# A change to a kernel

A Trainium2 kernel in raw Bass. Each change is traced through the code before it is run; then its result is given, and at the end why.

## The inputs

From the reference program:

~~~python
D_MODEL = 1024
BATCH = 1
SEQ = 512
DEPTH = 1
CHUNK = 128
N_SGU_GROUPS = 8
SGU_WIDTH = D_MODEL
SGU_GROUP_DIM = SGU_WIDTH // N_SGU_GROUPS
N_HEADS = 8
HEAD_DIM = 128
ATTN_WIDTH = N_HEADS * HEAD_DIM
Q_BLOCK = 128
D_FF = -(-8 * D_MODEL // (3 * 256)) * 256
EPS = 1e-6
_IN_SIZES = (SGU_WIDTH, SGU_WIDTH, ATTN_WIDTH, ATTN_WIDTH, ATTN_WIDTH, D_MODEL, D_MODEL, N_HEADS)
IN_WIDTH = sum(_IN_SIZES)
IN_SPLITS = tuple(int(s) for s in np.cumsum(_IN_SIZES)[:-1])
SC_WIDTH = D_MODEL // 4
SC_GROUPS = 4
SC_KERNEL = 3
SB_HEAD_DIM = 64
SB_HEADS = (D_MODEL // 4) // SB_HEAD_DIM
SB_WIDTH = SB_HEADS * SB_HEAD_DIM
SB_BLOCK = 128
SSM_INNER = D_MODEL // 2
SSM_HEAD_DIM = 64
SSM_HEADS = SSM_INNER // SSM_HEAD_DIM
SSM_GROUPS = 2
SSM_STATE = 64
SSM_CONV = 4
SSM_CHUNK = 256
SSM_CONV_DIM = SSM_INNER + 2 * SSM_GROUPS * SSM_STATE
N_BRANCH = 3
FFN_HIDDEN = -(-8 * D_MODEL // (3 * 256)) * 256
NORM_EPS = 1e-6
N_MOD = 6
IN_PROJ = sum(PROJ_SIZES)
def setup_inputs(seed=0):
    out = dict(first_inputs(seed))
    for name, value in second_inputs(seed + 1).items():
        if name != "x":
            out[name + "_2"] = value
    return out
def setup_inputs(seed=0):
    import zlib
    import numpy as np
    out = dict(_drawn_inputs(seed))
    spreads = {}
    factors = {'g_post_mix_2': 3.342,
     'g_pre_ffn_2': 2.841,
     'g_post_ffn_2': 3.59,
     'ssm_conv_b_2': 8.0,
     'ssm_a_log_2': 4.113,
     'ssm_d_2': 7.059,
     'ssm_norm_w_2': 8.0}
    for name, (base, spread) in spreads.items():
        noise = np.random.default_rng([zlib.crc32(name.encode()), seed]).standard_normal(out[name].shape)
        drawn = base * np.exp(spread * noise) if base else spread * noise
        out[name] = __import__('jax').numpy.asarray(drawn.astype(out[name].dtype))
    for name, factor in factors.items():
        out[name] = (out[name] * factor).astype(out[name].dtype)
    return out
~~~

## The kernel

This version passes the check below. Parts that the changes do not touch are left out, as marked.

~~~python
from contextlib import ExitStack
import numpy as np
import concourse.bass as bass
from concourse import mybir
F32 = mybir.dt.float32
F32R = mybir.dt.float32r
ALU = mybir.AluOpType
ACT = mybir.ActivationFunctionType
AX_X = mybir.AxisListType.X
P = 128
TOK = 512
NT = TOK // P
D = 1024
KD = D // P
FF = 2816
KF = FF // P
HEADS = 8
# ... lines 18 to 23 left out
SSM_HD = 64
CONV_K, SHORT_K = 4, 3
PAD = CONV_K
# ... lines 27 to 33 left out
    units, first = [], {}
# ... lines 35 to 37 left out
        first[stage] = len(units)
# ... lines 39 to 56 left out
UNITS, FIRST = lay_out_stream()
# ... lines 58 to 62 left out
STILL = Pace()
# ... lines 64 to 72 left out
def build(nc, a, out):
    with ExitStack() as ctx:
        base = 16512
        def at(name, kb, shape, dt=F32):
            return nc.alloc_sbuf_tensor_at(name, shape, dt, offset=base + int(kb * KB))
# ... lines 78 to 88 left out
        A = 96
# ... lines 90 to 109 left out
        act_hi = at("act_hi", A + 0, [P, KF, TOK], F32R)
        act_lo = at("act_lo", A + 44, [P, KF, TOK], F32R)
# ... lines 112 to 114 left out
        sc_lo = at("sc_lo", A + 12, [P, 2, TOK], F32R)
        ssm_hi = at("ssm_hi", A + 16, [P, 4, TOK], F32R)
# ... lines 117 to 123 stand in the diff
        sp_lo = at("sp_lo", A + 40, [P, 1280], F32R)
        conv_tmp = at("conv_tmp", A + 13, [P, TOK])
# ... lines 126 to 136 stand in the diff
        m2_lo = at("m2_lo", A + 56, [P, KD, TOK], F32R)
        sig = at("sig", A + 72, [P, 6, TOK])
        m2_tmp = at("m2_tmp", A + 84, [P, 2, TOK])
        M = 184
        ident_r = at("ident", M, [P, P], F32R)
        ident = ident_r[:].bitcast(F32)
        ones = at("ones", M + 0.5, [P, P])
        mask_qk = at("mask_qk", M + 1, [P, P], F32R)
        mask_st = at("mask_st", M + 1.5, [P, P], F32R)
# ... lines 146 to 151 left out
        mod_acc = at("mod_acc", M + 8.5, [P, 2, 512])
# ... lines 153 to 168 left out
        gain_4 = small("gain_4", KD)
        sgu_g = small("sgu_g", KD)
        bias_f = small("bias_f", 1)
        bias_dt = small("bias_dt", 1)
# ... lines 173 to 176 left out
        shift_col = [small(f"shift{n}", KD) for n in (1, 2)]
# ... lines 178 to 180 left out
        d_col = small("d_col", 4)
# ... lines 182 to 198 left out
        nacs_col = small("nacs_col", NT * HEADS)
        assert base + places[0] * KB <= 229344, places
        bank = ctx.enter_context(nc.psum_tensor("bank", [P, 8, 512], F32))
        def sems(*names):
            return [sem(n) for n in names]
# ... lines 204 to 210 left out
        x_again, wf_split = sems("x_again", "wf_split")
        x_loaded = sems(*(f"x_loaded{t}" for t in range(NT)))
        y_squared, x_squared, y_root, x_root, ln_root = sems("y_squared", "x_squared", "y_root", "x_root", "ln_root")
        xn_a_ready, xn_b_ready, tr_ready = sems("xn_a_ready", "xn_b_ready", "tr_ready")
        h_hi_done, h_lo_done, stats_done, var_ready = sems("h_hi_done", "h_lo_done", "stats_done", "var_ready")
        gain_in, x_added, stored, sq_shifted = sems("gain_in", "x_added", "stored", "sq_shifted")
        c_ready, mod_zero, mod_b_in, mod_summed = sems("c_ready", "mod_zero", "mod_b_in", "mod_summed")
        mod_w_in = sems("mod_w_in0", "mod_w_in1")
        mod_read, mod_out = sems("mod_read", "mod_out")
        row_mm, row_lin, row_ln, row_ready, rows_turned, cols_ready = sems(
            "row_mm", "row_lin", "row_ln", "row_ready", "rows_turned", "cols_ready")
        rows_split = sem("rows_split")
        score_ready, max_ready, prob_ready, prob_scaled = sems("score_ready", "max_ready", "prob_ready", "prob_scaled")
        pt_ready, pt_copied, pv_done, head_out, gated_b = sems("pt_ready", "pt_copied", "pv_done", "head_out", "gated_b")
        wsp_tr, wsp_done, v_normed, sgu_ready = sems("wsp_tr", "wsp_done", "v_normed", "sgu_ready")
        merged, merged_hi, merged_lo = sems("merged", "merged_hi", "merged_lo")
        act_hi_done, act_lo_done = sems("act_hi_done", "act_lo_done")
        pads_zero, conv_even, conv_odd, silu_x, z_silu = sems("pads_zero", "conv_even", "conv_odd", "silu_x", "z_silu")
# ... lines 229 to 236 stand in the diff
        m2_ready, m2_hi_done, m2_lo_done = sems("m2_ready", "m2_hi_done", "m2_lo_done")
        def wait(eng, s, value):
            if not isinstance(value, int) or value > 0:
                eng.wait_ge(s, value)
        def wait_used(eng, n, pace=STILL):
            if n < 0:
                assert pace is STILL
                return
            kind, value = UNITS[n]["used"]
            if kind == "full":
                wait(eng, acc_full, value + pace.by(4 * pace.rounds))
            else:
                wait(eng, mid_used, value + pace.by(pace.mids))
        def wait_full(eng, n, b, pace=STILL):
            wait(eng, acc_full, UNITS[n]["full"] + b + 1 + pace.by(4 * pace.rounds))
        def wait_emptied(eng, n, b, pace=STILL):
            u = UNITS[n]
            wait(eng, emptied[2 * u["half"] + b], u["round"] + 1 + pace.by(pace.rounds))
        def ktiles(t, k, width):
            return t[:, :].rearrange("p (k c) -> p k c", c=width)[:, 0:k, :]
        class Chain:
            def __init__(self, eng, s):
                self.eng, self.sem, self.count, self.turn, self.each = eng, s, 0, None, 0
            def then(self, ins):
                self.count += 1
                ins.then_inc(self.sem, 1)
                self.wait()
            def wait(self):
                v = self.count if self.turn is None else self.count + self.turn * self.each
                self.eng.wait_ge(self.sem, v)
# ... lines 267 to 272 left out
        n_out, n_up, n_dn = FIRST["out"], FIRST["up"], FIRST["down"]
        n_qk2, n_v2, n_x, n_z, n_sc = (FIRST[s] for s in ("sbqk", "sbv", "xbc", "z", "sc"))
        n_mg, n_out2, n_up2, n_dn2 = FIRST["merge"], FIRST["out2"], FIRST["up2"], FIRST["down2"]
        WIDTH = [TOK - P * j for j in range(NT)]
        START = [sum(WIDTH[:j]) for j in range(NT)]
        ATT_TASKS = [(h, i) for h in range(HEADS) for i in range(NT)]
        SB_TASKS = [(h, j) for h in range(SB_HEADS) for j in reversed(range(NT))]
        SSD_TASKS = [(h, j) for h in range(HEADS) for j in range(NT)]
# ... lines 281 to 445 left out
        def _(gp):
# ... lines 447 to 485 left out
            def mod_pair(pair):
                for which, chunk in enumerate(MOD_PAIRS[pair]):
                    m, col = 2 * pair + which, 512 * chunk
                    acc = mod_acc[:, which, :]
                    wait(gp, mod_read, pair)
                    gp.memset(acc, 0.0).then_inc(mod_zero, 1)
                    gp.wait_ge(mod_zero, m + 1)
                    gp.dma_start(mod_acc[0:1, which, :], a["mod_b_2"][:, col:col + 512]).then_inc(mod_b_in, 16)
                    for k in range(KD):
                        s, step = k % 2, KD * m + k
                        for ahead in ([0, 1] if k == 0 else [k + 1] if k + 1 < KD else []):
                            gp.dma_start(mod_raw[:, ahead % 2, :], mod_w[ahead, :, col:col + 512]).then_inc(mod_w_in[ahead % 2], 16)
                        gp.wait_ge(mod_w_in[s], 16 * (step // 2 + 1))
                        then(gp.tensor_scalar(mod_raw[:, s, :], mod_raw[:, s, :], c_silu[:, k:k + 1], None, ALU.mult))
                        if k == 0:
                            gp.wait_ge(mod_b_in, 16 * (m + 1))
                        ins = gp.tensor_tensor(acc, acc, mod_raw[:, s, :], ALU.add)
                        if k + 1 < KD:
                            then(ins)
                        else:
                            ins.then_inc(mod_summed, 1)
                            gp.wait_ge(mod_summed, m + 1)
# ... lines 508 to 515 left out
            for t in range(NT):
                gp.wait_ge(var_ready, t + 1)
                var = mean_var[:, 2 * t + 1:2 * t + 2]
                then(gp.tensor_scalar(var, var, EPS, None, ALU.add))
                gp.tensor_tensor(inv_rms[:, t:t + 1], var, power[:], ALU.pow).then_inc(ln_root, 1)
# ... lines 521 to 526 stand in the diff
                wait_emptied(gp, n_x + c // 2, 1)
                for k in reversed(range(CONV_K)):
                    o = PAD - (CONV_K - 1) + k
                    x, w = xbc_raw[:, c, o:o + TOK], conv_w[:, 6 * k + c:6 * k + c + 1]
                    if k == CONV_K - 1:
                        then(gp.tensor_scalar(xs_t[:, c, :], x, w, conv_b[:, c:c + 1], ALU.mult, ALU.add))
                        continue
                    then(gp.tensor_scalar(conv_tmp[:], x, w, None, ALU.mult))
                    ins = gp.tensor_tensor(xs_t[:, c, :], xs_t[:, c, :], conv_tmp[:], ALU.add)
                    if k > 0:
                        then(ins)
# ... lines 538 to 547 stand in the diff
            post_norm(2)
            mod_pair(5)
        @block.scalar
        def _(act):
            then = Chain(act, act_chain).then
            def split(n, pace=STILL, part=None):
                if n >= len(UNITS):
                    return
                u = UNITS[n]
                s, size = u["slot"], 512 * u["kt"]
                wait(act, raw_in[s], u["raw"] + pace.by(pace.raw[s]))
                wait_used(act, n - 2, pace)
                cols = slice(0, size) if part is None else slice(size // 2 * part, size // 2 * (part + 1))
                ins = act.copy(w_hi[s][:, cols], raw[s][:, cols])
                if part != 0:
                    ins.then_inc(hi_done, 1)
# ... lines 564 to 570 left out
            def hi_part(c, gain, shift, k, g):
# ... lines 572 to 574 left out
                scale, src, dst = gain[:, k:k + 1], turned(k, g), h_hi[:, k, token_half(g)]
# ... lines 576 to 584 left out
            def post_norm(k, n0, units, xn, gain, shift):
# ... lines 586 to 597 left out
                for what, t in steps(ACT_LAST if k == 3 else ACT_STEPS):
                    if what == "q":
                        square_bank(1, t)
                    elif what == "e":
                        act.wait_ge(y_squared, 8 * k + NT + t + 1)
                        act.wait_ge(sq_shifted, 1)
                        act.activation(rms_y[:, t:t + 1], sq_y[:, NT + t:NT + t + 1], ACT.Sqrt,
                                       bias=sq_y[:, t:t + 1]).then_inc(y_root, 1)
# ... lines 606 to 626 left out
            def take(n, b, dst, pace=STILL, func=ACT.Copy, scale=1.0):
                wait_full(act, n, b, pace)
                act.activation(dst, bank[:, 2 * UNITS[n]["half"] + b, :], func, scale=scale).then_inc(
                    emptied[2 * UNITS[n]["half"] + b], 1)
# ... lines 631 to 683 left out
            with act.Fori(0, 2) as i:
                pace = pair_pace(i)
                for j in range(2):
                    split(n_k + j + 1, pace)
                    dst = k_t[:, bass.ds(4 * i + 2 * j, 1), :]
# ... lines 689 to 734 left out
            for s in range(len(SB_TASKS) + 1):
# ... lines 736 to 747 left out
                if s > 0:
                    w = WIDTH[SB_TASKS[s - 1][1]]
                    act.wait_ge(e_ready, s)
                    wait(act, av_done, s - 2)
                    act.activation(att[:, (s - 1) % 2, 0:w], bank[:, 4 + (s - 1) % 2, 0:w], ACT.Exp).then_inc(att_ready, 1)
# ... lines 753 to 758 left out
            for hp in range(2):
                act.wait_ge(av_done, 8 * (hp + 1))
                act.copy(sb_hi[:, hp, :], bank[:, 6 + hp, :]).then_inc(sb_hi_done, 1)
            act.preload_act_table(ACT.Silu)
            for c in range(6):
                act.wait_ge(conv_odd if c % 2 else conv_even, c // 2 + 1)
                act.activation(xs_t[:, c, :], xs_t[:, c, :], ACT.Silu).then_inc(silu_x, 1)
            for c in range(4):
                wait_emptied(act, n_z + c // 2, c % 2)
# ... lines 768 to 789 stand in the diff
                for f in range(2):
                    take(n, f, sig[:, 2 * g + f, :], pace, ACT.Sigmoid)
            def merged_hi_parts(pair, p, pace):
                for f in range(2):
                    act.wait_ge(m2_ready, 2 * pair + f + 1 + pace.by(2))
                    act.copy(m2_hi[:, bass.ds(2 * p + (2 * pair + f), 1), :].rearrange("p a n -> p (a n)"),
                             m2_tmp[:, f, :]).then_inc(m2_hi_done, 1)
            split(n_mg + 1)
            gate_pair(n_mg, 0, STILL)
            for c in range(2):
                act.wait_ge(short_done, c + 1)
                act.copy(sc_hi[:, c, :], sc_raw[:, 4 + c, PAD:PAD + TOK]).then_inc(sc_hi_done, 1)
# ... lines 802 to 804 left out
            for c in range(4):
                act.wait_ge(y_normed, c + 1)
                act.copy(ssm_hi[:, c, :], y_ssm[:, c, :]).then_inc(ssm_hi_done, 1)
# ... lines 808 to 821 left out
        def _(dve):
            chain = Chain(dve, dve_chain)
            then = chain.then
            def split(n, pace=STILL, part=None):
                if n >= len(UNITS):
                    return
                u = UNITS[n]
                s, size = u["slot"], 512 * u["kt"]
                wait(dve, hi_done, n + 1 + pace.by(pace.units))
                cols = slice(0, size) if part is None else slice(size // 2 * part, size // 2 * (part + 1))
                ins = dve.tensor_tensor(w_lo[s][:, cols], raw[s][:, cols], w_hi[s][:, cols].bitcast(F32), ALU.subtract)
                if part != 0:
                    ins.then_inc(lo_done, 1)
            def take(n, b, dst, pace=STILL):
                wait_full(dve, n, b, pace)
                dve.tensor_copy(dst, bank[:, 2 * UNITS[n]["half"] + b, :]).then_inc(emptied[2 * UNITS[n]["half"] + b], 1)
# ... lines 838 to 842 left out
            def lo_part(c, gain, shift, k, g):
                src, hi, lo = turned(k, g), h_hi[:, k, token_half(g)].bitcast(F32), h_lo[:, k, token_half(g)]
# ... lines 845 to 864 left out
            def post_norm(k, n0, units, old, xn, gain, shift):
# ... lines 866 to 870 left out
                wait(dve, gain_in, 16 * k)
                for j in range(units):
                    split(n0 + j + 1)
                    if k >= 2 and j == 0:
                        mod_gate(k + 2, k, 4 if k == 2 else 6)
# ... lines 876 to 881 stand in the diff
                    split(n0 + units + j + 1)
                for what, t in steps(DVE_LAST if k == 3 else DVE_STEPS):
                    if what == "m":
                        gain_bank(1, t)
                    elif what == "x":
# ... lines 887 to 895 left out
                        for half in range(2):
                            was = strips(old[:, t, HALVES[half]]) if k == 0 else x_part(t, half)
                            dve.scalar_tensor_tensor(x_part(t, half), y_part(k, t, half), inv_rms[:, t:t + 1], was,
                                                     ALU.mult, ALU.add).then_inc(x_added, 1)
# ... lines 900 to 925 left out
            def hidden(n0, which):
                def tile(n, m_hi, m_lo, j, pace):
                    wait_emptied(dve, n, 0, pace)
                    wait_full(dve, n, 1, pace)
                    wait(dve, lo_done, n + 2 + pace.by(pace.units))
                    up = 2 * UNITS[n]["half"] + 1
                    dve.tensor_tensor(bank[:, 4 + j, :], bank[:, up, :], silu_t[:, j, :], ALU.mult).then_inc(emptied[up], 1)
                    dve.wait_ge(act_hi_done, KF * which + (n - n0) + 1 + pace.by(2))
                    dve.tensor_tensor(m_lo, bank[:, 4 + j, :], m_hi.bitcast(F32), ALU.subtract).then_inc(act_lo_done, 1)
# ... lines 935 to 937 left out
                with dve.Fori(0, KF // 2 - 1) as i:
                    pace = pair_pace(i)
                    for j in range(2):
                        n, m = n0 + 2 + j, bass.ds(2 * i + (j + 2), 1)
                        split(n + 1, pace)
# ... lines 943 to 952 stand in the diff
                dve.wait_ge(mod_read, pair + 1)
                dve.tensor_tensor(gain_row[:, 0:512], gain_row[:, 0:512], bank[:, b, :], ALU.mult)
                dve.tensor_tensor(gain_row[:, 512:1024], gain_row[:, 512:1024], bank[:, b + 1, :], ALU.mult).then_inc(mod_out, 1)
            def split_rows(src, dst):
                then(dve.tensor_scalar(dst[:], h_hi[:, 0, :].bitcast(F32), 0.0, None, ALU.mult))
                then(dve.tensor_copy(dst[0:HEADS, :], src))
                dve.tensor_tensor(dst[32:32 + HEADS, :], src, dst[0:HEADS, :].bitcast(F32), ALU.subtract).then_inc(rows_split, 1)
            for what, t in steps(DVE_HEAD):
                if what == "n":
                    dve.wait_ge(x_root, t + 1)
                    for cols, ready in zip(HALVES, (xn_a_ready, xn_b_ready)):
                        dve.tensor_scalar(xn_1[:, t, cols], x_in[:, t, cols], inv_rms[:, t:t + 1], None, ALU.mult).then_inc(ready, 1)
# ... lines 965 to 986 left out
            ra, rb = row_a[0:HEADS, :], row_b[0:HEADS, :]
# ... lines 988 to 1027 left out
            for t in range(NT):
                dve.wait_ge(ln_root, t + 1)
                dve.tensor_scalar(v_sgu[:, t, :], v_sgu[:, t, :], mean_var[:, 2 * t:2 * t + 1], inv_rms[:, t:t + 1],
                                  ALU.subtract, ALU.mult).then_inc(v_normed, 1)
            dve.wait_ge(gated_b, KD)
            for f in range(KD):
# ... lines 1034 to 1037 left out
                wait(dve, merged_hi, f - 1)
                then(dve.scalar_tensor_tensor(
                    m.rearrange("p (c t) -> p c t", t=P), bank[:, 4 + f % 2, :].rearrange("p (c t) -> p c t", t=P),
                    sgu_g[:, f:f + 1], b_sp[:, f, :].unsqueeze(1).broadcast_to([P, NT, P]), ALU.mult, ALU.add))
                wait_emptied(dve, n, f % 2)
                then(dve.tensor_tensor(m, m, u_act[:, f % 2, :], ALU.mult))
                then(dve.scalar_tensor_tensor(m, gates[:, f, :], 1.0, m, ALU.add, ALU.mult))
                dve.tensor_tensor(m, m, q_t[:, f, :], ALU.add).then_inc(merged, 1)
                dve.wait_ge(merged_hi, f + 1)
                dve.scalar_tensor_tensor(mrg_lo[:, f, :], m, 0.5, mrg_hi[:, f, :].bitcast(F32), ALU.mult,
                                         ALU.subtract).then_inc(merged_lo, 1)
# ... lines 1049 to 1055 stand in the diff
                    split(n_qk2 + j + 1)
                if j == 0:
                    wait_full(dve, n_qk2, 1)
                    b = 2 * UNITS[n_qk2]["half"] + 1
# ... lines 1060 to 1074 stand in the diff
            dve.tensor_tensor_scan(rb, rb, rb, 0.0, ALU.add, ALU.bypass).then_inc(row_ready, 1)
            split(n_x + 1)
            dve.wait_ge(pads_zero, 1)
            def convolve(c, k):
                o = PAD - (CONV_K - 1) + k
                x, w, out_c = xbc_raw[:, c, o:o + TOK], conv_w[:, 6 * k + c:6 * k + c + 1], xs_t[:, c, :]
# ... lines 1081 to 1085 left out
                else:
                    dve.scalar_tensor_tensor(out_c, x, w, out_c, ALU.mult, ALU.add).then_inc(conv_even, 1)
            for s in range(len(SB_TASKS) + 2):
# ... lines 1089 to 1103 left out
                for q in SB_QUARTERS[s - 1] if 0 < s <= len(SB_TASKS) else []:
                    m = q // 4
                    if q % 4 == 3:
                        take(n_x + m, 1, xbc_raw[:, 2 * m + 1, PAD:PAD + TOK] if m < 3 else z_t[:, 2 * m - 5, :])
                        split(n_x + m + 2, part=0)
            for hp in range(2):
                dve.wait_ge(sb_hi_done, hp + 1)
                dve.tensor_tensor(sb_lo[:, hp, :], bank[:, 6 + hp, :], sb_hi[:, hp, :].bitcast(F32), ALU.subtract).then_inc(sb_lo_done, 1)
            dve.wait_ge(rows_turned, 1)
            dve.tensor_copy(dt_col[:], bank[:, 5, 0:NT * HEADS])
            dve.tensor_scalar(nacs_col[:], bank[:, 5, NT * HEADS:2 * NT * HEADS], -1.0, None, ALU.mult).then_inc(cols_ready, 1)
            dve.wait_ge(av_done, len(SB_TASKS))
# ... lines 1116 to 1155 stand in the diff
            wait_emptied(dve, n_sc + 1, 1)
            wait_emptied(dve, n_sc + 2, 0)
            wait_emptied(dve, n_sc + 2, 1)
            wait_emptied(dve, n_sc, 0)
            wait_emptied(dve, n_sc, 1)
            for c in range(2):
                p_, o_ = sc_raw[:, 2 + c, :], sc_raw[:, 4 + c, PAD:PAD + TOK]
# ... lines 1163 to 1166 left out
                dve.tensor_tensor(o_, o_, sc_raw[:, c, PAD:PAD + TOK], ALU.mult).then_inc(short_done, 1)
            for c in range(2):
                dve.wait_ge(sc_hi_done, c + 1)
                dve.tensor_tensor(sc_lo[:, c, :], sc_raw[:, 4 + c, PAD:PAD + TOK], sc_hi[:, c, :].bitcast(F32), ALU.subtract).then_inc(sc_lo_done, 1)
            dve.wait_ge(ss_ready, 1)
            dve.tensor_scalar(ms_ssm[:], bank[:, 4, 0:2 * NT], 1.0 / 256, EPS, ALU.mult, ALU.add).then_inc(ms2_ready, 1)
            split(n_mg + 2)
            dve.wait_ge(rr_ready, 1)
# ... lines 1175 to 1181 stand in the diff
                dve.scalar_tensor_tensor(y_ssm[:, c, :], y_ssm[:, c, :], norm_w[:, c:c + 1], bank[:, 4 + c // 2, :],
                                         ALU.mult, ALU.mult).then_inc(y_normed, 1)
            for c in range(4):
                dve.wait_ge(ssm_hi_done, c + 1)
                dve.tensor_tensor(ssm_lo[:, c, :], y_ssm[:, c, :], ssm_hi[:, c, :].bitcast(F32), ALU.subtract).then_inc(ssm_lo_done, 1)
            def merge(n, pair, p, pace):
# ... lines 1188 to 1218 left out
        def _(pe):
# ... lines 1220 to 1231 left out
            def feature_tile(n, f, pace=STILL, ks=range(KD)):
                u = UNITS[n]
                if ks[0] == 0:
                    wait(pe, lo_done, n + 1 + pace.by(pace.units))
                    wait(pe, emptied[2 * u["half"] + f], u["round"] + pace.by(pace.rounds))
                for k in ks:
                    feature_part(n, f, k)
# ... lines 1239 to 1268 left out
            def f_pairs(n0, turns):
                with pe.Fori(0, turns) as i:
                    for j in range(2):
                        for f in range(2):
                            feature_tile(n0 + j, f, pair_pace(i))
# ... lines 1274 to 1301 left out
            def down(n0, which):
                if which == 1:
                    with pe.Fori(0, 2) as c:
                        for j in range(6):
                            u = UNITS[n0 + j]
                            pe.wait_ge(act_lo_done, KF * which + u["k0"] + u["kt"])
                            token_unit(n0 + j, act_hi, act_lo, u["k0"], j == 0, j == 5, down_pace(c))
                    return
                for j in range(10):
# ... lines 1311 to 1316 stand in the diff
                    pe.wait_ge(h_lo_done, 2 * KD * c + KD)
                for t in (2 * g, 2 * g + 1):
# ... lines 1319 to 1325 left out
            def last_pair(n0, x_hi, x_lo, c, xn):
                first = UNITS[n0 - 1]["used"][0] == "full"
                for g in range(2):
                    for n in (n0, n0 + 1):
# ... lines 1330 to 1332 left out
                        wait(pe, lo_done, n + 1)
                        for t in (2 * g, 2 * g + 1):
                            ts = slice(P * t, P * t + P)
                            if n == n0 and first:
                                wait(pe, emptied[t], u["round"])
# ... lines 1338 to 1346 left out
            def narrow():
# ... lines 1348 to 1350 left out
                    ins = pe.matmul(bank[0:40, 4, :], both[:, k, :], h_lo[:, k, :], start=False, stop=k == KD - 1)
                ins.then_inc(row_mm, 1)
# ... lines 1353 to 1359 stand in the diff
                pe.wait_ge(mod_summed, 2 * pair + 2)
                for w in range(2):
                    ins = pe.matmul(bank[:, b + w, :], ones[:], mod_acc[:, w, :], start=True, stop=True)
                ins.then_inc(mod_read, 1)
            def head_row(h):
                return head_sel[:, h:h + 1].to_broadcast([P, P])
# ... lines 1366 to 1414 left out
            for f in range(KD):
                feature_tile(n_u + f // 2, f % 2)
                if f % 2 == 1:
                    pe.wait_ge(v_normed, NT)
                    pe.wait_ge(wsp_done, 2)
                    for g in (f - 1, f):
                        wait(pe, merged, g - 1)
                        for c in range(NT):
                            ins = pe.matmul(bank[:, 4 + g % 2, P * c:P * c + P], v_sgu[:, c, P * g:P * g + P], w_sp_t[:, g, :],
                                            start=True, stop=True)
# ... lines 1425 to 1438 stand in the diff
                wait_emptied(pe, n_qk2 + 1, f)
            for t in range(NT):
                wait_emptied(pe, n_v2, t)
            def eighth(r):
                feature_tile(n_x + r // 8, (r // 4) % 2, ks=range(2 * (r % 4), 2 * (r % 4) + 2))
            for s in range(len(SB_TASKS) + 2):
                if s < len(SB_TASKS):
                    h, j = SB_TASKS[s]
                    rows, w = slice(SSM_HD * (h % 2), SSM_HD * (h % 2) + SSM_HD), WIDTH[j]
                    wait(pe, att_ready, s - 1)
# ... lines 1449 to 1451 left out
                if 1 <= s <= len(SB_TASKS):
# ... lines 1453 to 1460 left out
                    for sp in (sp_hi, sp_lo):
                        ins = pe.matmul(o[:, 0:w], neg_suffix[:], sp[:, START[j]:START[j] + w], start=False, stop=sp is sp_lo,
                                        skip_group_check=True)
# ... lines 1464 to 1466 left out
                if s >= 2:
                    h, j = SB_TASKS[s - 2]
                    pe.wait_ge(att_ready, s - 1)
                    rows = slice(SSM_HD * (h % 2), SSM_HD * (h % 2) + SSM_HD)
# ... lines 1471 to 1488 left out
            for j in range(NT):
                for c in range(4):
                    ins = pe.transpose(bank[:, 4 + j, P * c:P * c + P], xs_t[:, c, P * j:P * j + P], ident[:])
                ins.then_inc(xs_turned, 1)
            for s in range(8):
                g, j = divmod(s, NT)
                rows = slice(SSM_HD * g, SSM_HD * g + SSM_HD)
                if s < 4:
                    pe.wait_ge(xdt_done, s + 1)
                else:
                    pe.wait_ge(cb_done, s - 3)
                pe.matmul(bank[:, 4 + s % 4, 0:WIDTH[j]], xs_t[rows, 4, P * j:P * j + P], xs_t[rows, 5, P * j:TOK],
# ... lines 1501 to 1526 stand in the diff
            def branches(n, pace):
                u = UNITS[n]
                hi, lo = ktiles(w_hi[u["slot"]], 8, 256), ktiles(w_lo[u["slot"]], 8, 256)
                wait(pe, lo_done, n + 1 + pace.by(pace.units))
                for f in range(2):
                    fs = slice(P * f, P * f + P)
                    wait(pe, emptied[2 + f], u["round"] + pace.by(pace.rounds))
# ... lines 1534 to 1540 left out
            for g in range(2):
                for t in range(NT):
                    for c in (2 * g, 2 * g + 1):
                        q = NT * g + t
                        ins = pe.matmul(bank[:, 4, q:q + 1], z_t[:, c, P * t:P * t + P], ones[:, 0:1],
                                        start=(c % 2 == 0), stop=(c % 2 == 1))
            ins.then_inc(ss_ready, 1)
            gate_unit(n_mg + 1, STILL)
            pe.wait_ge(rr_diags, 1)
            for g in range(2):
# ... lines 1551 to 1557 stand in the diff
            pe.wait_ge(ssm_lo_done, 4)
            pe.wait_ge(mod_out, 4)
            branches(n_mg + 3, STILL)
            with pe.Fori(0, 3) as p:
                for g in range(3):
                    gate_unit(n_mg + 4 + g, merge_pace(p))
                branches(n_mg + 7, merge_pace(p))
# ... lines 1565 to 1589 left out
~~~

## The check

Each version is built for the chip and then run in the instruction-level simulator with its race detector on. The run must end, and the outputs must be finite and agree with the reference within bounds. A version can fail by a data race, a semaphore race, a deadlock, NaN or inf, wrong values, a read of memory that it has not written, or a refusal by the build. The simulator fills memory that was never written with NaN and refuses most reads of bytes that still belong to an earlier tile.

## Change 1, to the kernel above

~~~diff
--- before.py
+++ after.py
@@ -117,7 +117,7 @@
         ssm_lo = at("ssm_lo", A + 24, [P, 4, TOK], F32R)
         qk2 = at("qk2", A + 16, [P, 4, TOK])
         v2 = at("v2", A + 24, [P, NT, 256])
-        sc_raw = at("sc_raw", A + 16, [P, 6, TOK + PAD])
+        sc_raw = at("sc_raw", A + 18, [P, 6, TOK + PAD])
         z_t = at("z_t", A + 32, [P, 4, TOK])
         y_ssm = at("y_ssm", A + 40, [P, 4, TOK])
         sp_hi = at("sp_hi", A + 8, [P, 1280], F32R)
@@ -126,11 +126,13 @@
         xs_t = at("xs_t", A + 48, [P, 6, TOK])
         sp_tmp = at("sp_tmp", A + 60, [P, 2, TOK])
         att = at("att", A + 64, [P, 2, TOK])
-        xdt = at("xdt", A + 60, [P, NT, TOK])
+        xdt = at("xdt", A + 60, [P, NT * HEADS, 2 * SSM_HD], F32R)
+        xdt_tmp = at("xdt_tmp", A + 76, [P, NT, TOK])
         xbc_raw = at("xbc_raw", A + 68, [P, 6, TOK + PAD])
-        cb = at("cb", A + 68, [P, 2, 1280])
-        decay = at("decay", A + 78, [P, 2, TOK])
-        g_ssd = at("g_ssd", A + 82, [P, 2, TOK])
+        cb = at("cb", A + 8, [P, 2, 1280])
+        decay = [at(f"decay{j}", A + kb, [P, TOK - P * j]) for j, kb in enumerate((56, 58, 30.5, 59.5))]
+        g_hi = at("g_hi", A + 76, [P, 1280], F32R)
+        g_lo = at("g_lo", A + 81, [P, 1280], F32R)
         a_rows = at("a_rows", A + 86, [P, TOK], F32R)
         rr_diag = at("rr_diag", A + 68, [P, 2 * NT, P])
         m2_hi = at("m2_hi", A + 40, [P, KD, TOK], F32R)
@@ -229,8 +231,10 @@
         z2_ready, ln_done, sp_ready, e_ready, att_ready, av_done, sb_hi_done, sb_lo_done = sems(
             "z2_ready", "ln_done", "sp_ready", "e_ready", "att_ready", "av_done", "sb_hi_done", "sb_lo_done")
         short_done, sc_hi_done, sc_lo_done = sems("short_done", "sc_hi_done", "sc_lo_done")
-        xs_turned, xdt_done, cb_ready, cb_done = sems("xs_turned", "xdt_done", "cb_ready", "cb_done")
-        dec_ready, dec_done, g_ready, ys_done, y_pair = sems("dec_ready", "dec_done", "g_ready", "ys_done", "y_pair")
+        xs_turned, xdt_done, xdt_hi_done, xdt_lo_done, cb_ready, cb_done = sems(
+            "xs_turned", "xdt_done", "xdt_hi_done", "xdt_lo_done", "cb_ready", "cb_done")
+        dec_ready, dec_done, g_ready, g_hi_done, g_lo_done, ys_done, y_head, y_pair = sems(
+            "dec_ready", "dec_done", "g_ready", "g_hi_done", "g_lo_done", "ys_done", "y_head", "y_pair")
         y_gated, sq_done, ss_ready, ms2_ready, rr_ready = sems("y_gated", "sq_done", "ss_ready", "ms2_ready", "rr_ready")
         rr_diags, rr_spread = sems("rr_diags", "rr_spread")
         y_normed, ssm_hi_done, ssm_lo_done = sems("y_normed", "ssm_hi_done", "ssm_lo_done")
@@ -521,6 +525,7 @@
             post_norm(0)
             mod_pair(1)
             mod_pair(2)
+            mod_pair(3)
             post_norm(1)
             gp.wait_ge(pads_zero, 1)
             for c in (1, 3, 5):
@@ -538,10 +543,17 @@
                     else:
                         ins.then_inc(conv_odd, 1)
                         gp.wait_ge(conv_odd, c // 2 + 1)
-            mod_pair(3)
-            for c in range(4):
+            def square_y(c):
                 gp.wait_ge(y_gated, c + 1)
                 gp.tensor_tensor(z_t[:, c, :], y_ssm[:, c, :], y_ssm[:, c, :], ALU.mult).then_inc(sq_done, 1)
+            for s, (h, j) in enumerate(SSD_TASKS):
+                cols = slice(START[j], START[j] + WIDTH[j])
+                gp.wait_ge(g_hi_done, s + 1)
+                wait(gp, ys_done, s - 3)
+                gp.tensor_tensor(g_lo[:, cols], decay[j][:], g_hi[:, cols].bitcast(F32), ALU.subtract).then_inc(g_lo_done, 1)
+                if s % 8 == 6 and s > 8:
+                    square_y(s // 8 - 1)
+            square_y(3)
             gp.wait_ge(ms2_ready, 1)
             gp.tensor_tensor(rr_ssm[:], ms_ssm[:], power[:, 0:1].to_broadcast([P, 2 * NT]), ALU.pow).then_inc(rr_ready, 1)
             mod_pair(4)
@@ -768,22 +780,32 @@
                 act.activation(z_t[:, c, :], z_t[:, c, :], ACT.Silu).then_inc(z_silu, 1)
             take(n_sc, 0, sc_raw[:, 0, PAD:PAD + TOK])
             act.preload_act_table(ACT.Exp)
+            for j in range(NT):
+                act.wait_ge(xdt_done, j + 1)
+                act.copy(xdt[:, HEADS * j:HEADS * j + HEADS, 0:SSM_HD],
+                         xdt_tmp[:, j, :].rearrange("p (h d) -> p h d", d=SSM_HD)).then_inc(xdt_hi_done, 1)
             for s in range(8):
                 g, j = divmod(s, NT)
                 act.wait_ge(cb_ready, s + 1)
                 act.copy(cb[:, g, START[j]:START[j] + WIDTH[j]], bank[:, 4 + s % 4, 0:WIDTH[j]]).then_inc(cb_done, 1)
-            for s, (h, j) in enumerate(SSD_TASKS):
-                w = WIDTH[j]
-                act.wait_ge(dec_ready, s + 1)
-                wait(act, g_ready, s - 1)
-                act.activation(decay[:, s % 2, 0:w], bank[:, 4 + s % 2, 0:w], ACT.Exp,
-                               bias=nacs_col[:, HEADS * j + h:HEADS * j + h + 1]).then_inc(dec_done, 1)
+            for s in range(len(SSD_TASKS) + 1):
+                if s < len(SSD_TASKS):
+                    h, j = SSD_TASKS[s]
+                    act.wait_ge(dec_ready, s + 1)
+                    wait(act, g_lo_done, s - 3)
+                    act.activation(decay[j][:], bank[:, 4 + s % 2, 0:WIDTH[j]], ACT.Exp,
+                                   bias=nacs_col[:, HEADS * j + h:HEADS * j + h + 1]).then_inc(dec_done, 1)
+                if s > 0:
+                    j = SSD_TASKS[s - 1][1]
+                    act.wait_ge(g_ready, s)
+                    wait(act, ys_done, s - 4)
+                    act.copy(g_hi[:, START[j]:START[j] + WIDTH[j]], decay[j][:]).then_inc(g_hi_done, 1)
                 if s in (0, 1):
                     split(n_sc + 2, part=s)
-                if s == 16:
+                if s == 17:
                     take(n_sc + 1, 0, sc_raw[:, 2, PAD:PAD + TOK])
-                if s in (17, 18):
-                    split(n_mg, part=s - 17)
+                if s in (18, 19):
+                    split(n_mg, part=s - 18)
             take(n_sc + 2, 0, sc_raw[:, 4, PAD:PAD + TOK])
             act.preload_act_table(ACT.Sigmoid)
             def gate_pair(n, g, pace):
@@ -876,6 +898,8 @@
                         dve.wait_ge(mod_out, 3 + k)
                 for t in range(NT):
                     gain_bank(0, t)
+                if k == 1:
+                    mod_columns(3, gain_4, True)
                 if k == 3:
                     dve.tensor_scalar(sq_y[:, 0:NT], sq_y[:, 0:NT], EPS, None, ALU.add).then_inc(sq_shifted, 1)
                 for j in range(units - 1):
@@ -943,10 +967,11 @@
                         tile(n, act_hi[:, m, :].rearrange("p a n -> p (a n)"), act_lo[:, m, :].rearrange("p a n -> p (a n)"), j, pace)
             def mod_columns(pair, dst, scale):
                 dve.wait_ge(mod_read, pair + 1)
+                src = bank[:, 7, KD * pair:KD * pair + KD]
                 if scale:
-                    ins = dve.scalar_tensor_tensor(dst[:], bank[:, 7, 0:KD], 1.0, dst[:], ALU.add, ALU.mult)
+                    ins = dve.scalar_tensor_tensor(dst[:], src, 1.0, dst[:], ALU.add, ALU.mult)
                 else:
-                    ins = dve.tensor_copy(dst[:], bank[:, 7, 0:KD])
+                    ins = dve.tensor_copy(dst[:], src)
                 ins.then_inc(mod_out, 1)
             def mod_gate(pair, k, b):
                 dve.wait_ge(gain_in, 16 * k)
@@ -1049,7 +1074,9 @@
             post_norm(0, n_out, 2, x_in, xn_2, gain_2, None)
             hidden(n_up, 0)
             dve.wait_ge(small_2_in, 16 * SMALL_2)
+            dve.wait_ge(mod_read, 3)
             mod_columns(1, gain_3, True)
+            mod_columns(2, shift_col[1], False)
             post_norm(1, n_dn, 6, None, xn_1, gain_3, shift_col[0])
             for j in range(2):
                 if j > 0:
@@ -1060,15 +1087,14 @@
                     dve.tensor_scalar(qk2[:, 1, :], bank[:, b, :], SSM_HD ** -0.5, None, ALU.mult).then_inc(emptied[b], 1)
                 else:
                     take(n_qk2 + j, 1, qk2[:, 3, :])
+            dve.memset(xbc_raw[:, :, 0:PAD], 0.0).then_inc(pads_zero, 1)
             split(n_v2 + 1)
+            dve.wait_ge(row_mm, 2)
+            then(dve.tensor_scalar(ra, bank[0:HEADS, 4, :], bias_dt[0:HEADS, :], None, ALU.add))
+            dve.tensor_tensor(ra, ra, bank[32:32 + HEADS, 4, :], ALU.add).then_inc(row_lin, 1)
             for t in range(1, NT, 2):
                 wait_full(dve, n_v2, t)
                 dve.tensor_copy(v2[:, t, :], bank[:, t, 0:256]).then_inc(emptied[t], 1)
-            mod_columns(2, shift_col[1], False)
-            dve.memset(xbc_raw[:, :, 0:PAD], 0.0).then_inc(pads_zero, 1)
-            dve.wait_ge(row_mm, 2)
-            then(dve.tensor_scalar(ra, bank[0:HEADS, 4, :], bias_dt[0:HEADS, :], None, ALU.add))
-            dve.tensor_tensor(ra, ra, bank[32:32 + HEADS, 4, :], ALU.add).then_inc(row_lin, 1)
             dve.wait_ge(row_ln, 2)
             then(dve.scalar_tensor_tensor(ra, ra, 0.0, rb, ALU.max, ALU.add))
             then(dve.tensor_scalar(rb, ra, a_neg[0:HEADS, :], -1.0, ALU.mult, ALU.mult))
@@ -1116,40 +1142,45 @@
             dve.memset(sc_raw[:, 2:4, 0:PAD], 0.0).then_inc(pads_zero, 1)
             for j in range(NT):
                 dve.wait_ge(xs_turned, j + 1)
-                dve.tensor_tensor(xdt[:, j, :].rearrange("p (h d) -> p h d", d=SSM_HD),
+                dve.tensor_tensor(xdt_tmp[:, j, :].rearrange("p (h d) -> p h d", d=SSM_HD),
                                   bank[:, 4 + j, :].rearrange("p (h d) -> p h d", d=SSM_HD),
                                   dt_col[:, HEADS * j:HEADS * j + HEADS].unsqueeze(2).broadcast_to([P, HEADS, SSM_HD]),
                                   ALU.mult).then_inc(xdt_done, 1)
-            take(n_sc, 1, sc_raw[:, 1, PAD:PAD + TOK])
             dve.wait_ge(row_ready, 1)
             split_rows(rb, a_rows)
-            def gate_z(c):
+            for j in range(NT):
+                cols = slice(HEADS * j, HEADS * j + HEADS)
+                dve.wait_ge(xdt_hi_done, j + 1)
+                dve.tensor_tensor(xdt[:, cols, SSM_HD:], xdt_tmp[:, j, :].rearrange("p (h d) -> p h d", d=SSM_HD),
+                                  xdt[:, cols, 0:SSM_HD].bitcast(F32), ALU.subtract).then_inc(xdt_lo_done, 1)
+            take(n_sc, 1, sc_raw[:, 1, PAD:PAD + TOK])
+            def finish_head(h):
+                c, rows = h // 2, slice(SSM_HD * (h % 2), SSM_HD * (h % 2) + SSM_HD)
+                o = bank[:, 6 + h % 2, :]
+                dve.wait_ge(ys_done, NT * (h + 1))
+                dve.tensor_tensor(y_ssm[rows, c, :], o[0:SSM_HD, :], o[SSM_HD:P, :], ALU.add).then_inc(y_head, 1)
+            def finish_pair(c):
+                dve.wait_ge(y_head, 2 * c + 2)
+                then(dve.scalar_tensor_tensor(y_ssm[:, c, :], xs_t[:, c, :], d_col[:, c:c + 1], y_ssm[:, c, :], ALU.mult, ALU.add))
                 dve.wait_ge(z_silu, c + 1)
-                dve.wait_ge(y_pair, c + 1)
                 dve.tensor_tensor(y_ssm[:, c, :], y_ssm[:, c, :], z_t[:, c, :], ALU.mult).then_inc(y_gated, 1)
             for s, (h, j) in enumerate(SSD_TASKS):
-                w, g = WIDTH[j], h // 4
                 dve.wait_ge(dec_done, s + 1)
                 if s == 0:
                     dve.wait_ge(cb_done, 8)
-                wait(dve, ys_done, s - 1)
-                dve.tensor_tensor(g_ssd[:, s % 2, 0:w], decay[:, s % 2, 0:w], cb[:, g, START[j]:START[j] + w],
-                                  ALU.mult).then_inc(g_ready, 1)
+                dve.tensor_tensor(decay[j][:], decay[j][:], cb[:, h // 4, START[j]:START[j] + WIDTH[j]], ALU.mult).then_inc(g_ready, 1)
                 if s in (0, 1):
                     split(n_sc + 2, part=s)
-                if s == 16:
+                if j == 3 and h > 0:
+                    finish_head(h - 1)
+                if s == 17:
                     take(n_sc + 1, 1, sc_raw[:, 3, PAD:PAD + TOK])
-                if s in (17, 18):
-                    split(n_mg, part=s - 17)
-                if s % 8 == 2 and s > 8:
-                    finish_pair = (s - 8) // 8
-                    dve.wait_ge(ys_done, 8 * (finish_pair + 1))
-                    dve.scalar_tensor_tensor(y_ssm[:, finish_pair, :], xs_t[:, finish_pair, :], d_col[:, finish_pair:finish_pair + 1],
-                                             bank[:, 6 + finish_pair % 2, :], ALU.mult, ALU.add).then_inc(y_pair, 1)
-                    gate_z(finish_pair)
-            dve.wait_ge(ys_done, len(SSD_TASKS))
-            dve.scalar_tensor_tensor(y_ssm[:, 3, :], xs_t[:, 3, :], d_col[:, 3:4], bank[:, 7, :], ALU.mult, ALU.add).then_inc(y_pair, 1)
-            gate_z(3)
+                if s in (18, 19):
+                    split(n_mg, part=s - 18)
+                if j == 1 and h > 0 and h % 2 == 0:
+                    finish_pair(h // 2 - 1)
+            finish_head(HEADS - 1)
+            finish_pair(3)
             take(n_sc + 2, 1, sc_raw[:, 5, PAD:PAD + TOK])
             split(n_mg + 1)
             wait_emptied(dve, n_sc + 1, 0)
@@ -1175,7 +1206,6 @@
             for q in range(2 * NT):
                 ins = dve.tensor_scalar(rr_diag[:, q, :], ident[:], rr_ssm[:, q:q + 1], None, ALU.mult)
             ins.then_inc(rr_diags, 1)
-            mod_columns(3, gain_4, True)
             split(n_mg + 3)
             for c in range(4):
                 dve.wait_ge(rr_spread, c // 2 + 1)
@@ -1311,6 +1341,9 @@
                     u = UNITS[n0 + j]
                     pe.wait_ge(act_lo_done, KF * which + u["k0"] + u["kt"])
                     token_unit(n0 + j, act_hi, act_lo, u["k0"], j % 6 == 0, j == 5, STILL)
+                    if j == 5:
+                        pe.wait_ge(mod_out, 3)
+                        mod_columns(3)
                 last_pair(n0 + 10, act_hi, act_lo, 2, xn_1)
             def turn_half(c, xn, g):
                 if g == 1:
@@ -1353,7 +1386,7 @@
             def mod_columns(pair):
                 pe.wait_ge(mod_summed, 2 * pair + 2)
                 for q in range(KD):
-                    ins = pe.matmul(bank[:, 7, q:q + 1], mod_acc[:, q // 4, P * (q % 4):P * (q % 4) + P], ones[:, 0:1],
+                    ins = pe.matmul(bank[:, 7, KD * pair + q:KD * pair + q + 1], mod_acc[:, q // 4, P * (q % 4):P * (q % 4) + P], ones[:, 0:1],
                                     start=True, stop=True)
                 ins.then_inc(mod_read, 1)
             def mod_gate(pair, b):
@@ -1425,14 +1458,15 @@
                         ins.then_inc(sgu_ready, 1)
             out_chunks(n_out, mrg_hi, mrg_lo, merged_lo, 1, xn_2)
             first_pair(1, xn_2, n_up)
-            f_pairs(n_up + 2, KF // 2 - 1)
+            f_pairs(n_up + 2, 5)
             mod_columns(1)
+            f_pairs(n_up + 12, KF // 2 - 6)
+            mod_columns(2)
             down(n_dn, 0)
             first_pair(2, xn_1, n_qk2)
             pe.wait_ge(wf_split, 4)
             narrow()
             token_unit(n_v2, h_hi, h_lo, 0, True, True, STILL, 256)
-            mod_columns(2)
             pe.wait_ge(row_lin, 2)
             for f in range(2):
                 wait_emptied(pe, n_qk2, f)
@@ -1501,26 +1535,23 @@
                           start=True, stop=True).then_inc(cb_ready, 1)
             pe.wait_ge(cb_done, 8)
             pe.wait_ge(rows_split, 2)
-            for s in range(len(SSD_TASKS) + 2):
+            pe.wait_ge(xdt_lo_done, NT)
+            for s in range(len(SSD_TASKS) + 3):
                 if s < len(SSD_TASKS):
-                    (h, j), b = SSD_TASKS[s], 4 + s % 2
-                    w = WIDTH[j]
+                    (h, j), o = SSD_TASKS[s], bank[:, 4 + s % 2, :]
                     wait(pe, dec_done, s - 1)
-                    if w > P:
-                        pe.matmul(bank[:, b, P:w], head_row(h), a_rows[:, P * j + P:TOK], start=True, stop=True)
-                    pe.matmul(bank[:, b, 0:P], head_row(h), a_rows[:, P * j:P * j + P], start=True, stop=False)
-                    pe.matmul(bank[:, b, 0:P], ident_r[:], mask_st[:], start=False, stop=True).then_inc(dec_ready, 1)
-                    if s % 2 == 0:
-                        r = s // 2
-                        feature_tile(n_sc + 1 + r // 8, (r // 4) % 2, ks=range(2 * (r % 4), 2 * (r % 4) + 2))
-                if s >= 2:
-                    h, j = SSD_TASKS[s - 2]
-                    rows = slice(SSM_HD * (h % 2), SSM_HD * (h % 2) + SSM_HD)
-                    pe.wait_ge(g_ready, s - 1)
-                    if h % 2 == 0 and j == 0:
-                        wait(pe, y_pair, h // 2 - 1)
-                    pe.matmul(bank[rows, 6 + (h // 2) % 2, P * j:TOK], xdt[:, j, SSM_HD * h:SSM_HD * h + SSM_HD], g_ssd[:, s % 2, 0:WIDTH[j]],
-                              start=(j == 0), stop=(j == NT - 1)).then_inc(ys_done, 1)
+                    pe.matmul(o[:, 0:WIDTH[j]], head_row(h), a_rows[:, P * j:TOK], start=True, stop=True)
+                    pe.matmul(o[:, 0:P], ident_r[:], mask_st[:], start=False, stop=True, skip_group_check=True).then_inc(dec_ready, 1)
+                    feature_tile(n_sc + 1 + s // 16, (s // 8) % 2, ks=range(s % 8, s % 8 + 1))
+                if s >= 3:
+                    h, j = SSD_TASKS[s - 3]
+                    pe.wait_ge(g_lo_done, s - 2)
+                    if j == 0:
+                        wait(pe, y_head, h - 1)
+                    for g in (g_hi, g_lo):
+                        ins = pe.matmul(bank[:, 6 + h % 2, P * j:TOK], xdt[:, HEADS * j + h, :], g[:, START[j]:START[j] + WIDTH[j]],
+                                        start=(j == 0 and g is g_hi), stop=(j == NT - 1 and g is g_lo))
+                    ins.then_inc(ys_done, 1)
             def gate_unit(n, pace):
                 for f in range(2):
                     feature_tile(n, f, pace)
@@ -1551,7 +1582,6 @@
                 for t in range(NT):
                     ins = pe.matmul(bank[:, 4 + g, P * t:P * t + P], ones[:], rr_diag[:, NT * g + t, :], start=True, stop=True)
                 ins.then_inc(rr_spread, 1)
-            mod_columns(3)
             gate_unit(n_mg + 2, STILL)
             pe.wait_ge(sb_lo_done, 2)
             pe.wait_ge(sc_lo_done, 2)
~~~

### Trace

1. Hunks, in order.
 - Layout: `sc_raw` to A+18, `xdt` now 16 KiB F32R at A+60, new `xdt_tmp` at A+76, `cb` to A+8, `decay` as four pieces, `g_hi`/`g_lo` at A+76/A+81.
 - Semaphores: adds `xdt_hi_done`, `xdt_lo_done`, `g_hi_done`, `g_lo_done`, `y_head`.
 - GpSimd: `mod_pair(3)` earlier, a new g_lo loop over SSD_TASKS, `square_y`.
 - ScalarE: xdt hi copies, decay Exp, g_hi copies, take/split moved to s=17..19.
 - VectorE: `mod_columns(3, gain_4)` inside post_norm(1), pair-indexed columns of bank 7, `mod_columns(2)` before post_norm(1), row_lin and pads_zero moved.
 - VectorE SSD: xdt_tmp, xdt lo, `finish_head`, `finish_pair`, decay multiplied in place; late `mod_columns(3)` removed.
 - TensorE: `mod_columns(1..3)` moved, f_pairs split into 5 and KF//2-6 = 5 turns, SSD loop with lag 3 and banks 6/7 per head.

2. Regions in KiB past A. xdt is 32*128*4 = 16 KiB, 60..76. xdt_tmp 76..84. xbc_raw is 6*516*4 = 12384 B, 68..80.1. cb is 10 KiB, 8..18. sc_raw 18..30.1. decay pieces are 56..58, 58..59.5, 30.5..31.5, 59.5..60. g_hi 76..81, g_lo 81..86, a_rows 86..88. The decay pieces 0, 1 and 3 lie inside xs_t chunks 4 and 5 (56..60), so these become the reuse questions.

3. Does decay overwrite xs_t 4 or 5 before the cb matmuls read them? The first Exp waits `dec_ready`, and PE issues that matmul after `pe.wait_ge(cb_done, 8)`, which follows all eight cb matmuls. Ordered.

4. Does xdt_tmp (76..84) land on xbc_raw channel 5 while GpSimd still convolves it? The cb matmuls read xs_t 4 and 5 and have no silu_x wait in their printed loop, nor do the transposes, so the wait for six must stand before the transposes, in lines left out. `xs_turned` then follows `silu_x`, which follows `conv_odd`. Each xdt_tmp write waits `xs_turned`. ScalarE's own xdt copies follow its waits on both conv semaphores and `av_done` 16, covering att at 64..68.

5. Is g_hi written over xdt_tmp while the lo subtraction reads it? ScalarE waited `dec_ready`, PE issued that after `pe.wait_ge(xdt_lo_done, NT)`. All four subtractions are complete. g_lo waits `g_hi_done`, later still.

6. cb at 8..18 against sp_hi (8..13) and qk2 (16..24): cb is written by ScalarE after it waited `av_done` 16, the end of those tasks. sc_lo at 12..16 is written only after the SSD loop on VectorE. sc_raw at 18 meets qk2 and v2 only after that same point. No clash.

7. mod_columns. Pair p uses bank 7 columns 8p..8p+7. VectorE waits `mod_read` 3 before reading pairs 1 and 2, so PE is not writing bank 7 for those pairs. PE's pair 3 waits `pe.wait_ge(mod_out, 3)`; the VectorE reader waits `mod_read` 4. GpSimd's `mod_pair(3)` needs mod_read 3, given after up-projection turn 10. PE's pair 3 needs mod_summed 8, given by GpSimd before its `post_norm(1)`. The cycle does not close. Later `pe.wait_ge(mod_out, 4)` is met.

8. Row hunk: row_lin is now produced before the odd v2 copies. PE signals row_mm 2 in `narrow()`, ahead of `token_unit(n_v2...)`, so VectorE blocks on nothing behind it. The pads memset moves earlier within the same queue, before xbc_raw takes. Closed.

9. SSD slots. PE at s=5 writes bank 5 after dec_done 4, and the reader of bank 5 was s=3, the fourth dec_done. decay[j] is reused every 4 tasks: ScalarE at s=4 waits g_lo_done 1, whose reader is task 0; its g_hi copy came earlier in the same queue and before g_hi_done 1. g_hi columns: the copy for task 4 at s=5 waits ys_done 1. g_lo at s=4 waits ys_done 1. Counts match.

10. split timing at s=18: VectorE part 0 waits hi_done n_mg+1, given only by ScalarE's part 1 at its s=19. ScalarE there needs g_ready 19, already given by VectorE s=18, and dec_ready 20, needing dec_done 18. No cycle from the splits.

11. Operand legality of `finish_head`: `o[0:SSM_HD, :]` and `o[SSM_HD:P, :]` both lie in PSUM. The Trainium skill (PSUM page) states that a VectorE instruction may take one tensor input from PSUM, and that a second is read as zeros with no error. Whether the build or simulator objects is not shown. At best this is a chip-side value fault (the hi-part and lo-part sum would lose the lower half); a refusal cannot be ruled out.

12. Now y_head on VectorE. SSD_TASKS runs h outer, j inner, s = 4h+j. `if j == 3 and h > 0: finish_head(h - 1)` fires at s=7 (head 0), s=11 (head 1), s=15 (head 2). Each adds one to y_head. `if j == 1 and h > 0 and h % 2 == 0: finish_pair(h // 2 - 1)` fires first at h=2, j=1, s=9, with c=0. It executes `dve.wait_ge(y_head, 2 * c + 2)`, thus y_head >= 2.

13. What is y_head at s=9? Only finish_head(0), at s=7, has run: the value is 1. Can another engine supply the second? y_head is a new name, so no left-out unchanged line increments it, and the only increment is in `finish_head`, on this same VectorE queue, two iterations later. VectorE stops at s=9 for good.

14. Is s=9 reached? s=7: finish_head(0) waits ys_done 4, from PE iteration 6 (task 3), needing g_lo_done 4 and dec_done 5. VectorE has passed tasks 0..6, so these arrive. s=8 and 9 need dec_done 9 and 10; PE iteration 7 handles task 4 with h=1, j=0 and waits `y_head, h - 1` = 0, skipped. All reach. Afterwards ScalarE waits g_ready 11 at s=11, GpSimd stalls on g_hi_done, and PE waits y_head or dec_done. Everything stops. GpSimd's `square_y(0)` at s=14 needs y_gated 1, which never comes.

15. Weighing: the layout and modulation moves hold. The self-wait at s=9 holds on every schedule and depends on printed lines alone, so a deadlock is forecast. The two-PSUM operand could make a refusal come earlier, but no known message supports that, so it ranks second.

Verdict before the run: it deadlocks (chance of passing: 2 in 100).

### Result

The version was refused by the build.

~~~text
AssertionError: tensor_tensor: in0 and in1 cannot both be in PSUM; an instruction reads at most one non-scalar input from PSUM (copy one to SBUF first)
  line 1617, in kernel: build(nc, args, out)
  line 843, in build: @block.vector
  line 1175, in _: finish_head(h - 1)
  line 1161, in finish_head: dve.tensor_tensor(y_ssm[rows, c, :], o[0:SSM_HD, :], o[SSM_HD:P, :], ALU.add).then_inc(y_head, 1)
~~~

## Trying a fix

Step 11 found it: the assertion at line 1161, reached from line 1175, rejects in0 `o[0:SSM_HD, :]` and in1 `o[SSM_HD:P, :]`, both PSUM. One half must pass through SBUF. Steps 12 to 14 hold too: `finish_pair` at s=9 needs y_head 2, so it moves to odd h.

~~~diff
--- before.py
+++ after.py
@@ -1159,5 +1159,6 @@
                 o = bank[:, 6 + h % 2, :]
                 dve.wait_ge(ys_done, NT * (h + 1))
-                dve.tensor_tensor(y_ssm[rows, c, :], o[0:SSM_HD, :], o[SSM_HD:P, :], ALU.add).then_inc(y_head, 1)
+                then(dve.tensor_copy(y_ssm[rows, c, :], o[0:SSM_HD, :]))
+                dve.tensor_tensor(y_ssm[rows, c, :], y_ssm[rows, c, :], o[SSM_HD:P, :], ALU.add).then_inc(y_head, 1)
             def finish_pair(c):
                 dve.wait_ge(y_head, 2 * c + 2)
@@ -1178,5 +1179,5 @@
                 if s in (18, 19):
                     split(n_mg, part=s - 18)
-                if j == 1 and h > 0 and h % 2 == 0:
+                if j == 1 and h > 1 and h % 2 == 1:
                     finish_pair(h // 2 - 1)
             finish_head(HEADS - 1)
~~~

The add now has one SBUF and one PSUM input, and the chain wait orders it after the copy. `finish_pair` runs at s=13, 21 and 29, when y_head is 2, 4 and 6, just ahead of GpSimd's `square_y` at s=14, 22 and 30. y_head still counts one per head, after both reads of the bank. The risk is a fault in the left-out lines or in the moved layout that the refusal hid. Chance of passing: 80 in 100.

The patched version passed the check.

The pass confirms that the build accepts the split add and that the run ends with agreeing values; the patched version was not run on a chip. The patch cures both faults and keeps the layout and the hi/lo split, at one more VectorE copy per head. The move to s=13 was not tested alone. "Steps 12 to 14 hold too" is too broad: in step 14's stall PE would stop on `g_lo_done` 11, not on "y_head or dec_done".

## Why change 1 failed

The deciding rule is that a VectorE instruction takes at most one tensor input from PSUM; the message and the Trainium skill's PSUM page both give it. `bank` comes from `nc.psum_tensor`, and the builder applies the rule when it emits the line, before any semaphore order matters. Before change 1 the `y_pair` instruction read one slice of `bank`, with `xs_t` and `d_col` in SBUF.

On a chip. The build refuses this version, so no program exists and nothing reaches a chip.

The trace in hindsight. Step 11 found the two PSUM operands and their rule. It went wrong by leaving open whether the build objects, and step 15 then ranked it second because "no known message supports that". That both inputs lie in PSUM is decided by the line alone, and a build refusal comes before any wait can block.

The deadlock forecast from `finish_pair(0)` follows from the printed code but was never run. The patched version does not have it: `h > 1 and h % 2 == 1` places the calls after the second head of each pair.

One detail of step 14 is false: in that stall PE meets its `y_head` and `dec_done` waits and stops on `g_lo_done` 11.

To carry over. When a change gives one VectorE instruction two tensor inputs, for example two slices of a matmul result, check the memory of each: two PSUM inputs break a stated rule, and a build refusal ranks ahead of any deadlock found later in the same code.
